# A change to a kernel

A Trainium2 kernel in Tile. Each change is traced through the code before it is run; then its result is given, and at the end why.

## The inputs

From the reference program:

~~~python
D_MODEL = 1024
BATCH = 1
SEQ = 1024
DEPTH = 2
GRID_W = 64
CTX_LEN = 256
N_EVEN = (DEPTH + 1) // 2
N_ODD = DEPTH // 2
D_FF = -(-8 * D_MODEL // (3 * 256)) * 256
RMS_EPS = 1e-6
FOURIER_CH = D_MODEL // 2
FOURIER_GROUPS = 4
FOURIER_GDIM = FOURIER_CH // FOURIER_GROUPS
HY_CH = D_MODEL - FOURIER_CH
HY_ORDER = 2
HY_SHORT = 3
HY_BANDS = 16
HY_EMB = 1 + 2 * HY_BANDS
HY_FILTER_HID = 64
HY_FAST_DECAY = 0.3
HY_SLOW_DECAY = 1.5
HY_DECAY_TARGET = 1e-2
AB_IN = FOURIER_CH + (HY_ORDER + 1) * HY_CH
NA_HEADS = 16
NA_HEAD_DIM = D_MODEL // NA_HEADS
NA_KH_MAX = 8
NA_KW = 16
NA_QCOLS = NA_KW
NA_KCOLS = 2 * NA_KW
kernel_name = "hybrid_fnet_hyena_natten_dit"
_drawn_inputs = setup_inputs
def setup_inputs(seed: int = 0) -> dict:
    key = jax.random.key(seed)
    ks = jax.random.split(key, 26)
    D = D_MODEL
    def nrm(k, shape, s):
        return jax.random.normal(k, shape, jnp.float32) * s
    return {
        "x": nrm(ks[0], (BATCH, SEQ, D), 1.0),
        "c": nrm(ks[1], (BATCH, D), 1.0),
        "ctx": nrm(ks[2], (BATCH, CTX_LEN, D), 1.0),
        "c_ctx": nrm(ks[3], (D,), 1.0),
        "ada_w": nrm(ks[4], (DEPTH, D, 6 * D), 0.5 * D ** -0.5),
        "ada_b": nrm(ks[5], (DEPTH, 6 * D), 0.02),
        "norm1_g": 1.0 + nrm(ks[6], (DEPTH, D), 0.02),
        "norm2_g": 1.0 + nrm(ks[7], (DEPTH, D), 0.02),
        "ffn_w_gate": nrm(ks[8], (DEPTH, D, D_FF), D ** -0.5),
        "ffn_w_up": nrm(ks[9], (DEPTH, D, D_FF), D ** -0.5),
        "ffn_w_down": nrm(ks[10], (DEPTH, D_FF, D), D_FF ** -0.5),
        "ab_w_in": nrm(ks[11], (N_EVEN, D, AB_IN), D ** -0.5),
        "ab_w_out": nrm(ks[12], (N_EVEN, FOURIER_CH + HY_CH, D), D ** -0.5),
        "hy_conv_w": nrm(ks[13], (N_EVEN, HY_SHORT, (HY_ORDER + 1) * HY_CH), HY_SHORT ** -0.5),
        "hy_conv_b": nrm(ks[14], (N_EVEN, (HY_ORDER + 1) * HY_CH), 0.02),
        "hy_f_w1": nrm(ks[15], (N_EVEN, HY_EMB, HY_FILTER_HID), HY_EMB ** -0.5),
        "hy_f_b1": nrm(ks[16], (N_EVEN, HY_FILTER_HID), 0.02),
        "hy_f_freq": 1.0 + nrm(ks[17], (N_EVEN, HY_FILTER_HID), 0.02),
        "hy_f_w2": nrm(ks[18], (N_EVEN, HY_FILTER_HID, HY_FILTER_HID), HY_FILTER_HID ** -0.5),
        "hy_f_b2": nrm(ks[19], (N_EVEN, HY_FILTER_HID), 0.02),
        "hy_f_w3": nrm(ks[20], (N_EVEN, HY_FILTER_HID, 2 * HY_ORDER * HY_CH), HY_FILTER_HID ** -0.5),
        "hy_bias": nrm(ks[21], (N_EVEN, HY_ORDER, HY_CH), 0.5),
        "na_w_qkv": nrm(ks[22], (N_ODD, D, 3 * D), D ** -0.5),
        "na_w_out": nrm(ks[23], (N_ODD, D, D), D ** -0.5),
        "na_rpb": nrm(ks[24], (N_ODD, NA_HEADS, 2 * NA_KH_MAX - 1, 2 * NA_KW - 1), 0.1),
        "final_g": 1.0 + nrm(ks[25], (D,), 0.02),
    }
def setup_inputs(seed=0):
    import zlib
    import numpy as np
    out = dict(_drawn_inputs(seed))
    spreads = {}
    factors = {'norm1_g': 8.0,
     'norm2_g': 6.653,
     'hy_conv_b': 8.0,
     'hy_f_w1': 3.333,
     'hy_f_b1': 8.0,
     'hy_f_freq': 8.0,
     'hy_f_w2': 2.947,
     'hy_f_b2': 8.0,
     'hy_f_w3': 3.165,
     'na_rpb': 8.0,
     'final_g': 2.813}
    for name, (base, spread) in spreads.items():
        noise = np.random.default_rng([zlib.crc32(name.encode()), seed]).standard_normal(out[name].shape)
        drawn = base * np.exp(spread * noise) if base else spread * noise
        out[name] = __import__('jax').numpy.asarray(drawn.astype(out[name].dtype))
    for name, factor in factors.items():
        out[name] = (out[name] * factor).astype(out[name].dtype)
    return out
~~~

## The kernel

This version passes the check below. Parts that the changes do not touch are left out, as marked.

~~~python
import math
from contextlib import ExitStack, nullcontext
import numpy as np
import concourse.bass as bass
import concourse.tile as tile
from concourse import mybir
from concourse.masks import make_identity
F32 = mybir.dt.float32
F32R = mybir.dt.float32r
F16 = mybir.dt.float16
AF = mybir.ActivationFunctionType
ALU = mybir.AluOpType
AX = mybir.AxisListType.X
MUL, ADD, SUB, MAX, MIN = ALU.mult, ALU.add, ALU.subtract, ALU.max, ALU.min
P = 128
D = 1024
KB = D // P
LAT = 1024
# ... lines 19 to 23 left out
PCS = (2, 0, 1)
# ... lines 25 to 29 left out
    return np.ascontiguousarray(a, dtype=np.float32)
# ... lines 31 to 36 left out
def _parts16(x64):
    h = x64.astype(np.float16)
    return h, (x64 - h.astype(np.float64)).astype(np.float16)
# ... lines 40 to 48 left out
def hyena_consts(L):
    f = np.float32
    H = L // 2
# ... lines 52 to 60 left out
    lo = math.log(1e-2) / 1.5
    hi = math.log(1e-2) / 0.3
# ... lines 63 to 69 left out
    pi = math.pi
    ff = [np.cos(pi * ke * l / L), np.cos(pi * ko * l / L), np.sin(pi * ke * l / L), np.sin(pi * ko * l / L)]
    ff[3][0] = np.sin(pi * ko[0] / 2)
    n = np.arange(H)[:, None] + 0.5
    kes = ke.copy()
    kes[0, 0] = L
    vf = [np.cos(pi * ke * n / L), np.cos(pi * ko * n / L), np.sin(pi * kes * n / L), np.sin(pi * ko * n / L)]
    sc = np.ones((1, H))
    sc[0, 0] = 0.5
    vi = [(vf[0] * sc).T, vf[1].T, (vf[2] * sc).T, vf[3].T]
    def fwd(mats, by_freq):
        out = np.zeros((4, nb, P, 2, nb, P), np.float16)
        for i, m in enumerate(mats):
            for j, part in enumerate(_parts16(m)):
                b = part.reshape(nb, P, nb, P)
                out[i, :, :, j] = b.transpose(2, 1, 0, 3) if by_freq else b
        return out.reshape(4, nb, P, 2 * nb * P)
    hw = 256 if H >= 256 else H
    inv = np.zeros((H // hw, 4, P, nb, 512), np.float16)
    for i, m in enumerate(vi):
        off = 0 if hw == 256 else (0, 128, 128, 0)[i]
        for j, part in enumerate(_parts16(m)):
            for h in range(H // hw):
                for fb in range(nb):
                    inv[h, i, :, fb, j * 256 + off:j * 256 + off + hw] = part[fb * P:(fb + 1) * P, h * hw:(h + 1) * hw]
    return dict(za=z[ia].T, zb=z[ib].T, wa=wa, wb=wb, ff=fwd(ff, False), vf=fwd(vf, True), vi=inv)
def folded_consts(hl):
    L, H, Q = LAT, LAT // 2, LAT // 4
    pi = math.pi
    k = np.concatenate([np.arange(0, H, 2), np.arange(1, H, 2)])[None, :].astype(np.float64)
    n = np.arange(Q)[:, None] + 0.5
    ks = k.copy()
    ks[0, 0] = H
# ... lines 103 to 122 stand in the diff
            vi1[:, i, :, :, :, j] = part.reshape(2, 2, P, 2, Q).transpose(3, 0, 2, 1, 4)
# ... lines 124 to 130 stand in the diff
    nb = H // P
    sl = np.concatenate([np.arange(0, H, 2), np.arange(1, H, 2)])
    n = np.arange(H)[:, None].astype(np.float64)
    c = np.cos(2 * math.pi * n * sl[None, :] / L)
    s = np.sin(2 * math.pi * n * sl[None, :] / L)
    return sl, c, s, nb
def make_consts():
    out = {}
    hl, hc = hyena_consts(LAT), hyena_consts(CTX)
    z = np.zeros((66, 640), np.float32)
# ... lines 141 to 143 left out
    for t, h in (("l", hl), ("c", hc)):
        out["win_" + t] = np.stack([h["wa"], h["wb"]], axis=1)
        if t == "c":
            for k in ("ff", "vf", "vi"):
                out[k + "_" + t] = h[k]
    out.update(folded_consts(hl))
    sl, c, s, _ = fourier_consts(LAT)
    s[0, 256:] = s[256, 256:]
    fc = np.zeros((4, P, 2, 2, 256), np.float16)
    for i, m in enumerate((c, s)):
        for e in (0, 1):
            for j, part in enumerate(_parts16(m[:256, e * 256:e * 256 + 256])):
                fc[2 * i + e, :, :, j] = part.reshape(2, P, 256).transpose(1, 0, 2)
    out["fc_l"] = fc.reshape(4, P, 1024)
    _, c, s, _ = fourier_consts(CTX)
    fc = np.zeros((3, 2, P, 256), np.float32)
    for j in range(2):
        ch, sh = _hilo(c)[j], _hilo(s)[j]
# ... lines 162 to 166 left out
    for t, L in (("l", LAT), ("c", CTX)):
        g = np.concatenate([np.cos(cc), np.sin(cc)], axis=1) / math.sqrt(L * P)
        h, lo = _hilo(g)
# ... lines 170 to 185 left out
class Act:
    def __init__(self):
        self.t = {}
    def put(self, part, b, pc, ap):
        self.t[(part, b, pc)] = ap
    def ap(self, part, b, pc):
        if pc > 2:
            return self.t[(part, b, 1)][:, (pc - 3) * 256:(pc - 2) * 256]
        return self.t[(part, b, pc)]
# ... lines 195 to 201 left out
class Builder:
    def __init__(self, ctx, tc, a, out, taps=None, stop=None):
# ... lines 204 to 207 left out
        self.p4 = ent(tc.tile_pool(name="p4", bufs=20))
# ... lines 209 to 212 left out
        self.pw = ent(tc.tile_pool(name="pw", bufs=2))
        self.pp = ent(tc.tile_pool(name="pp", bufs=6, space=bass.MemoryType.PSUM))
        self.pq = ent(tc.tile_pool(name="pq", bufs=2, space=bass.MemoryType.PSUM))
        self.dr = ent(tc.tile_pool(name="dr", bufs=1, space=bass.MemoryType.DRAM))
        self.k = self.mk = self.pk = 0
        self.banks = 8
        self.sq = {}
# ... lines 220 to 224 left out
    def S4(self, dt=F32, w=1024):
        return self.p4.tile([P, w], dt, tag="s4", name=self.nm("s4"))
    def S2(self, dt=F32, w=512):
        return self.p2.tile([P, w], dt, tag="s2", name=self.nm("s2"))
    def G(self, dt=F32, w=512):
        return self.pg.tile([P, w], dt, tag="g", name=self.nm("g"))
    def T(self, dt=F32, w=512):
        self.tk = (getattr(self, "tk", 0) + 1) % 8
        if self.tk >= 6 and self.banks == 8 and not hasattr(self, "od"):
            return self.TK(dt, w)
        return self.pt.tile([P, w], dt, tag="t", name=self.nm("t"))
    def TK(self, dt=F32, w=512):
        return self.pko.tile([P, w], dt, tag="tk", name=self.nm("tk"))
    def PS(self):
        self.pk = (self.pk + 1) % self.banks
        return self.PQ() if self.pk >= 6 else self.pp.tile([P, 512], F32, tag="ps", name=self.nm("ps"))
    def PP(self):
        return self.pp.tile([P, 512], F32, tag="ps", name=self.nm("ps"))
    def PQ(self):
        return self.pq.tile([P, 512], F32, tag="pq", name=self.nm("pq"))
    def C(self, w, dt=F32, p=P):
        return self.cp.tile([p, w], dt, name=self.nm("c"), tag=self.nm("ct"))
    def DR(self, shape):
        return self.dr.tile(shape, F32, name=self.nm("d"), tag=self.nm("dt"))
    def ld(self, out, in_):
        self.last_ld = self.nc.sync.dma_start(out, in_).ins
    def lda(self, out, in_):
        self.nc.scalar.dma_start(out, in_)
    def ldr(self, out, in_):
        self.last_ldr = self.nc.gpsimd.dma_start(out, in_).ins
    def tap(self, name, ap):
        if self.taps is not None and name in self.taps:
# ... lines 257 to 261 left out
    def split(self, src, hi, lo, pool=False):
        nc = self.nc
        self.last_hi = nc.scalar.copy(hi, src).ins
        eng = nc.gpsimd if pool else nc.vector
        eng.tensor_tensor(lo, src, hi.bitcast(F32), SUB)
    def weights(self, src, w=1024, cut=False, keep=None, wide=False, load=None):
        st = self.S4() if wide else self.pw.tile([P, 1024], F32, tag="ws", name=self.nm("ws"))
# ... lines 269 to 271 left out
            hi = self.pw.tile([P, 1024], F32R, tag="wh", name=self.nm("wh"))
            lo = self.pw.tile([P, 1024], F32R, tag="wl", name=self.nm("wl"))
# ... lines 274 to 276 left out
    def mat(self, w, dt=F32R):
        self.mk ^= 1
        return self.pw.tile([P, w], dt, tag=("wh", "wl")[self.mk], name=self.nm("mat"))
    def cmat(self, w, src, view=None, small=False):
        if small:
            st, m = self.S2(F16), self.S2(F32R, w)
            self.ld(view(st[:, :w]) if view else st[:, :w], src)
            self.nc.scalar.copy(m, st[:, :w])
            return m
        st = self.pw.tile([P, w], F16, tag="ws", name=self.nm("cs"))
        self.ld(view(st) if view else st, src)
        m = self.mat(w)
        self.nc.scalar.copy(m, st)
        return m
    def lin(self, wh, wl, off, ks, x, pcs, view=lambda x: x):
        acc = {pc: self.PS() for pc in pcs}
# ... lines 293 to 300 left out
    def new_act(self, pcs=PCS, wide=True, blocks=range(KB)):
        act = Act()
        for pc in (0, 1):
            for b in blocks if pc in pcs else ():
                if wide:
                    t = self.S4(F32R)
                    act.put(0, b, pc, t[:, :512])
                    act.put(1, b, pc, t[:, 512:])
                else:
                    act.put(0, b, pc, self.S2(F32R))
                    act.put(1, b, pc, self.S2(F32R))
        if 2 in pcs:
            bl = list(blocks)
            for i in range(0, len(bl), 2):
                for part in (0, 1):
                    t = self.S2(F32R)
                    for j in range(2):
                        act.put(part, bl[i + j], 2, t[:, j * 256:(j + 1) * 256])
        return act
# ... lines 320 to 333 left out
        self.ada = {(l, c): self.C(48) for l in (0, 1) for c in (0, 1)}
# ... lines 335 to 364 left out
    def load_cond(self, conds=(0, 1), wide=True):
        self.cond = []
        for nme in [("c", "c_ctx")[i] for i in conds]:
            t = self.S4() if wide else None
            t = [t[:, :512], t[:, 512:]] if wide else [self.S2(), self.S2()]
            for j, x in enumerate(t):
                self.ld(x, self.a[nme][:, j * 512:(j + 1) * 512].partition_broadcast(P))
                self.nc.scalar.activation(x, x, AF.Silu)
            self.cond.append(t)
# ... lines 374 to 406 left out
        if pc not in self.sq:
# ... lines 408 to 411 left out
    def rms_begin(self, pc, accs=None, c0=0):
# ... lines 413 to 415 left out
        ps = self.PS() if self.banks == 8 else self.PQ()
# ... lines 417 to 425 left out
    def rms_end(self, pc, c, copy=True):
# ... lines 427 to 431 left out
        ps = self.PS() if self.banks == 8 else self.PQ()
# ... lines 433 to 446 left out
        hi, lo = act.ap(0, b, pc), act.ap(1, b, pc)
# ... lines 448 to 450 left out
        for pc, r in zip(pcs, self.rms(pcs)):
# ... lines 452 to 482 left out
        for sq, c0, cw in (("l", 0, 512), ("c", 512, 128)):
# ... lines 484 to 496 left out
        self.frg, self.rn, self.kap = {}, {}, {}
    def filter_raw(self, sq, raws, os=(0, 1)):
# ... lines 499 to 533 left out
    def filter_sum(self, sq, o, raw):
# ... lines 535 to 555 left out
        ps = self.PS()
        for cb in range(4):
            for s in (0, 1):
                self.mm(ps[:, cb * 2:cb * 2 + 1], accs[s][:, cb * P:(cb + 1) * P], self.ones[:, 0:1], s == 0, s == 1)
        nrm, rn, kap = self.C(4), self.C(4), self.C(4)
# ... lines 561 to 564 left out
        self.rn[(sq, o)], self.kap[(sq, o)] = rn, kap
    def filter_spectrum(self, sq, o, raw):
# ... lines 567 to 599 left out
        nxt = next(ops)
        for i in (0, 1, 2, 3):
            cls, eo = i % 2, i // 2
            accs = [self.PS() for _ in range(nb)]
            for b in range(nb):
# ... lines 605 to 609 left out
                nxt = next(ops)
# ... lines 611 to 619 left out
            if i == 0:
                for j in (0, 1):
                    self.mm(fpi[0:2, :], one, fh[j][0:1, :], False, j == 1)
                    for fb in range(nb):
                        sb = fb // 2 if sq == "l" else 2
                        self.mm(accs[fb], self.sgn[0:1, sb * P:(sb + 1) * P], fh[j][0:1, :], False, j == 1)
            for fb in range(nb):
                if i < 2:
                    self.frg[(sq, o, cls, fb)] = self.DR([3 if i == 0 and fb == 0 else 2, P, HC])
                d = self.frg[(sq, o, cls, fb)]
                t = fr0 if i == 0 and fb == 0 else self.S2()
                nc.scalar.copy(t, accs[fb])
                self.ld(d[eo], t)
                if i == 0 and fb == 0:
# ... lines 634 to 636 left out
        for _ in tot:
            pass
    def short_conv(self, acc, hb):
# ... lines 640 to 643 left out
        for pc in (0, 1, 2):
            w = WID[pc]
            t = self.S2()
            z[pc] = t
            nc.scalar.activation(t[:, :w], acc[pc][:, :w], AF.Identity, scale=w1, bias=bb)
            nc.vector.scalar_tensor_tensor(t[:, 1:w], acc[pc][:, 0:w - 1], w0, t[:, 1:w], op0=MUL, op1=ADD)
            nc.vector.scalar_tensor_tensor(t[:, 0:w - 1], acc[pc][:, 1:w], w2, t[:, 0:w - 1], op0=MUL, op1=ADD)
# ... lines 651 to 657 stand in the diff
        self.pd = [self.DR([P, 1280]) for _ in range(4)]
        self.xd = [[self.DR([P, 1280]) for _ in range(4)] for _ in range(2)]
        self.ab = {"l": [None] * 4, "c": [None] * 4}
# ... lines 661 to 672 stand in the diff
                    w = WID[pc]
                    nc.scalar.copy(t[:, :w], acc[pc][:, :w])
                    self.ld(self.pd[nb][:, pc * 512:pc * 512 + w], t[:, :w])
                continue
            hb = nb - 4
            z = self.short_conv(acc, hb)
            if hb < 8:
                for pc in PCS:
                    w = WID[pc]
                    self.ld(self.xd[hb // 4][hb % 4][:, pc * 512:pc * 512 + w], z[pc][:, :w])
            else:
                cb = hb - 8
                t = self.S4()
                for h in (0, 1):
                    x, y = (z[h][:, :256], z[1 - h][:, 256:][:, ::-1])
                    nc.vector.tensor_tensor(t[:, h * 256:h * 256 + 256], x, y, ADD)
                    nc.gpsimd.tensor_tensor(t[:, 512 + h * 256:768 + h * 256], x, y, SUB)
                self.ab["l"][cb] = t
                t = self.S2(F32, 256)
                nc.vector.tensor_tensor(t[:, :128], z[2][:, :128], z[2][:, 128:256][:, ::-1], ADD)
                nc.gpsimd.tensor_tensor(t[:, 128:], z[2][:, :128], z[2][:, 128:256][:, ::-1], SUB)
                self.ab["c"][cb] = t
    def turned(self, PS, src, c0):
        ps = PS()
        for cb in range(4):
            self.nc.tensor.transpose(ps[:, cb * P:(cb + 1) * P], src[cb][:, c0:c0 + P], self.ident)
        hi, lo = self.S2(F32R), self.S2(F32R)
        self.split(ps, hi, lo)
        return hi, lo
    def spectrum(self, PS, x, m, c0, lo):
        ps = PS()
        n = len(x)
        for b, (xh, xl) in enumerate(x):
            mh, ml = m[:, c0 + b * P:c0 + (b + 1) * P], m[:, c0 + lo + b * P:c0 + lo + (b + 1) * P]
            self.mm(ps, mh, xh, b == 0, False)
            self.mm(ps, mh, xl, False, False)
            self.mm(ps, ml, xh, False, b == n - 1)
        return ps
    def filtered(self, sq, o, cls, fb, spec, put):
        nc = self.nc
        d = self.frg[(sq, o, cls, fb)]
# ... lines 714 to 717 left out
        if cls == 0 and fb == 0:
            fr2 = self.S2()
            self.ld(fr2, d[2])
        c, s = spec
        for kind, (x0, x1, op) in enumerate((((c, fr), (s, g), SUB), ((c, g), (s, fr2), ADD))):
            t0, t1 = self.T(), self.T()
# ... lines 724 to 726 left out
            self.split(t0, *put(kind))
    def hyena_ctx(self, o, y):
        nc, a = self.nc, self.a
        PS = self.PQ
        rn, kap = self.rn[("c", o)], self.kap[("c", o)]
        tr = [self.turned(PS, self.ab["c"], s * P) for s in (0, 1)]
        yield
        Y = {}
        for cls in (0, 1):
# ... lines 736 to 745 stand in the diff
              for _, _, i in mats}
        for cb in range(4):
            for part, fi, i in mats:
                m = ms[i]
                yh, yl = (q[:, cb * P:(cb + 1) * P] for q in Y[(0, i) if i < 2 else (1, i - 2)])
                self.mm(acc[cb], yh, m[:, 0:256], fi == 0 and part == 0, False)
                self.mm(acc[cb], yh, m[:, 256:512], False, False)
                self.mm(acc[cb], yl, m[:, 0:256], False, fi == 1 and part == 1)
        yield
        for cb in range(4):
            ab = self.ab["c"][cb]
            xt = self.S2(F32, 256)
            self.ld(xt, self.xd[o][cb][:, 1024:])
            t = self.T()
            nc.vector.scalar_tensor_tensor(t[:, :256], ab, kap[:, cb:cb + 1], acc[cb], op0=MUL, op1=ADD)
            self.hy_back(t[:, :256], rn[:, cb:cb + 1], xt, ab[:, :P], ab[:, P:], o, y, cb, ((2, 0, False), (2, P, True)))
            if cb % 2:
                yield
    def hy_back(self, t, r, xt, a, b, o, y, cb, places):
        nc = self.nc
        w = t.shape[-1] // 2
        v = self.T()[:, :2 * w]
        nc.gpsimd.tensor_tensor(v[:, :w], t[:, :w], t[:, w:], ADD)
        nc.gpsimd.tensor_tensor(v[:, w:], t[:, :w], t[:, w:], SUB)
        nc.vector.scalar_tensor_tensor(v[:, :w], v[:, :w], r, xt[:, :w], op0=MUL, op1=MUL)
        nc.vector.scalar_tensor_tensor(v[:, w:], v[:, w:], r, xt[:, w:][:, ::-1], op0=MUL, op1=MUL)
        if o == 0:
# ... lines 773 to 778 stand in the diff
                hi, lo = hi[:, ::-1], lo[:, ::-1]
            self.split(v[:, i * w:(i + 1) * w], hi, lo)
    def hyena(self, o, y):
        nc, a = self.nc, self.a
        PS, Q = self.PS, 256
        ab = self.ab["l"]
        rn, kap = self.rn[("l", o)], self.kap[("l", o)]
# ... lines 786 to 834 stand in the diff
        forward(0, 3)
        yield
        inverse(acc, a["vi_l0"][0, 1], Y[(1, 0, 0)], 1, False, True)
        ev = []
        for cb in range(4):
# ... lines 840 to 854 stand in the diff
        base = []
        for cb in range(4):
            t = self.S4()
            base.append(t)
            nc.vector.tensor_tensor(t[:, :512], ev[cb], acc[cb], ADD)
            nc.vector.tensor_tensor(t[:, 512:], ev[cb], acc[cb], SUB)
            v = ab[cb].rearrange("p (s h c) -> p h s c", s=2, h=2)
            for h in (0, 1):
                x = halves(t[:, h * 512:h * 512 + 512])
                nc.vector.scalar_tensor_tensor(x, v[:, h], kap[:, cb:cb + 1], x, op0=MUL, op1=ADD)
# ... lines 865 to 894 stand in the diff
                self.mm(o, src[0][:, sl], cg[:, :256], True, False)
                self.mm(o, src[1][:, sl], cg[:, :256], False, False)
                self.mm(o, src[0][:, sl], cg[:, 256:], False, True)
            k = len(bs)
# ... lines 899 to 912 stand in the diff
        H = oe.shape[-1]
        nc.scalar.copy(so[:, :H], oo)
        lo, hi = raw
# ... lines 916 to 921 left out
        nc.vector.tensor_tensor(hi_v[:, 0, 0:hh], ev[:, 1, :], ov[:, 1, :], ADD)
        nc.vector.tensor_copy(hi[:, 0:1], mid)
    def fourier_alt(self, pe, q, qn, g):
# ... lines 925 to 936 stand in the diff
            self.ld(p1, self.pd[g][:, 512:1024])
            pe, po, e, d = self.T(), self.T(), self.T(), self.T()
            rv = p1[:, 1:][:, ::-1]
            nc.vector.tensor_tensor(pe[:, 1:], p0[:, 1:], rv, ADD)
            nc.vector.tensor_tensor(pe[:, 0:1], p0[:, 0:1], p1[:, 0:1], ADD)
            nc.gpsimd.tensor_tensor(po[:, 1:], p0[:, 1:], rv, SUB)
            self.fourier_alt(pe, q, qn, g)
            nc.vector.tensor_tensor(q[:, g:g + 1], q[:, g:g + 1], qn[:, g:g + 1], SUB)
            er, dr = pe[:, Q + 1:][:, ::-1], po[:, Q + 1:][:, ::-1]
            nc.vector.tensor_copy(e[:, 0:1], pe[:, 0:1])
            nc.vector.tensor_tensor(e[:, 1:Q], pe[:, 1:Q], er, ADD)
            nc.vector.tensor_tensor(e[:, Q:Q + 1], p0[:, 0:1], p1[:, 0:1], SUB)
            nc.vector.tensor_tensor(e[:, Q + 1:], pe[:, 1:Q], er, SUB)
            nc.vector.memset(d[:, 0:1], 0.0)
            nc.vector.tensor_tensor(d[:, 1:Q], po[:, 1:Q], dr, SUB)
            nc.vector.tensor_copy(d[:, Q:Q + 1], po[:, Q:Q + 1])
# ... lines 953 to 987 stand in the diff
                if i == 0:
                    for j in (0, 1):
# ... lines 990 to 1008 stand in the diff
            p = self.S2(F32, 256)
            self.ld(p, self.pd[g][:, 1024:])
            t = self.T(F32, 384)
# ... lines 1012 to 1018 left out
            nc.vector.tensor_tensor(pm[:, 0:1], p[:, 0:1], p[:, H:H + 1], SUB)
            self.fourier_alt(pe, q, qn, g)
            hi, lo = self.S2(F32R, 384), self.S2(F32R, 384)
# ... lines 1022 to 1027 stand in the diff
                self.mm(ps[:, :256], xh, m[:, :256], i == 0, False)
                self.mm(ps[:, :256], xl, m[:, :256], False, False)
                self.mm(ps[:, :256], xh, m[:, 256:], False, i == 2)
            nc.vector.tensor_tensor(q[:, g:g + 1], q[:, g:g + 1], qn[:, g:g + 1], SUB)
            self.mm(ps[:, 256:257], cgf, q[:, g:g + 1], True, True)
            nc.vector.tensor_copy(mid[:, g:g + 1], ps[:, 256:257])
            raw = self.S2(F32, 256)
            self.fourier_raw(ps[:, 0:P], ps[:, P:256], (raw[:, :P], raw[:, P:]), mid[:, g:g + 1])
            self.split(raw, y.ap(0, g, 2), y.ap(1, g, 2))
            yield
    def out_proj(self, wname, y, groups, h, l, m, after):
        nc, a = self.nc, self.a
        todo = [nb for pcs in groups for nb in range(KB)]
        ready = []
        def fetch():
            if todo:
                ready.append(self.weights(a[wname][todo.pop(0)]))
        fetch()
        for pcs in groups:
            for nb in range(KB):
                wh, wl = ready.pop(0)
                fetch()
                acc = self.lin(wh, wl, 0, range(KB), y, pcs)
                for pc in pcs:
# ... lines 1052 to 1066 left out
        self.X, self.raw = {}, {}
# ... lines 1068 to 1124 left out
        wh, wl = self.weights(src, wide=wide)
        return {"A11": (wh[:, :512], wl[:, :512]), "A12": (wh[:, 512:], wl[:, 512:])}
    def wino_weights(self, src, done=None, half=None):
# ... lines 1128 to 1135 left out
        else:
            for x in src:
                st.append(self.pw.tile([P, 1024], F32, tag="ws", name=self.nm("ws")))
# ... lines 1139 to 1142 left out
            wh = self.pw.tile([P, 1024], F32R, tag="wh", name=self.nm("wh"))
            wl = self.pw.tile([P, 1024], F32R, tag="wl", name=self.nm("wl"))
# ... lines 1145 to 1156 left out
        s3, s4 = self.T(), self.T()
# ... lines 1158 to 1172 left out
        def snap(ps, tile=tile):
# ... lines 1174 to 1180 left out
        pc = self.PS()
# ... lines 1182 to 1206 left out
        s.w, s.whole = w, False
        s.to(2)
        return s
    def ffn(self, l, u, h, hs, second, after, keep=None, begun={}):
# ... lines 1211 to 1243 left out
        def finish(i, gate):
            up = self.res
# ... lines 1246 to 1256 left out
        for i in range(NFB // 2):
            g, up = begun.get((i, 0)), begun.get((i, 1))
# ... lines 1259 to 1270 left out
            if up is None:
                up = Steps(self.wino_steps(w, self.TK))
# ... lines 1273 to 1299 left out
    def down(self, l, bops, sops, hidc, hs, h, todo, after, keep):
# ... lines 1301 to 1303 left out
        self.banks = 6
# ... lines 1305 to 1344 left out
        raw = {"A11": (0, 0), "A12": (1, 0), "A22": (1, 1)}
# ... lines 1346 to 1349 left out
        for p, (ak, bk, r, pc, final) in enumerate(seq):
            acc = sets[p % 2]
            late = []
            for i in range(n2):
# ... lines 1354 to 1358 left out
                if ak in raw:
                    k, q = raw[ak]
                    src = w[2 * i + k, q]
                else:
                    src = sops[i][ak]
# ... lines 1364 to 1373 left out
            for j in range(4):
                halves = l == 1 and p == 6 and j == 3
# ... lines 1376 to 1400 left out
                wh, wl = (self.pw.tile([P, 1024], F32R, tag=g, name=self.nm(g)) for g in ("wh", "wl"))
# ... lines 1402 to 1417 left out
        self.banks = 8
# ... lines 1419 to 1447 left out
        nc.gpsimd.partition_all_reduce(m2, m1, channels=P, reduce_op=bass.bass_isa.ReduceOp.max)
# ... lines 1449 to 1452 left out
    def attn_prep(self, pr, u):
# ... lines 1454 to 1457 left out
        def lin(wh, wl, pc, acc, view=lambda x: x):
# ... lines 1459 to 1466 left out
        def value(c):
            st = self.T()
            w = 512 if c < 4 else 256
            if c < 4:
                src = self.vd[0:LAT].rearrange("(g r w) c -> r w g c", g=4, r=4)
# ... lines 1472 to 1483 left out
        acc = {}
        wk = self.aw
        for pc in (0, 1, 2):
# ... lines 1487 to 1498 left out
        nxt = None
        for pc in (0, 1):
            for i, s in enumerate(lin(*wq, pc, acc, by_chunk)):
                if i == 3:
                    value(len(vt))
                if pc == 1 and i == 3 and pr < 7:
                    nxt = self.weights(a["wk"][pr + 1])
# ... lines 1506 to 1528 left out
        self.banks = 6
# ... lines 1530 to 1547 left out
        self.banks = 8
        for _ in prep:
# ... lines 1550 to 1579 left out
        pc = self.T()
# ... lines 1581 to 1587 left out
        for src, n in ((pc, 4), (bias[0], 3), (bias[1], 3)):
# ... lines 1589 to 1627 left out
        ps = self.PS()
# ... lines 1629 to 1632 left out
        nc.vector.scalar_tensor_tensor(ol, ps, self.vsi, oh.bitcast(F32), op0=MUL, op1=SUB)
# ... lines 1634 to 1644 left out
        tiles = []
# ... lines 1646 to 1650 left out
    def run(self):
# ... lines 1652 to 1660 left out
        def drain(g):
            for _ in g:
                pass
        xs, rs = {}, {}
        def norms():
# ... lines 1666 to 1702 left out
            for k, (b, pc) in enumerate(seq):
                if pc == 0:
                    u.t.update(self.new_act(pcs=(0, 1), blocks=(b,)).t)
# ... lines 1706 to 1712 left out
        next(mlp)
        ada1 = self.ada_first()
        next(ada1)
        next(fr)
        next(ng)
        drain(mlp)
        for _ in range(8):
            next(ada1)
        with self.tc.issue_after(self.clamp), self.tc.issue_after(self.sin):
            next(fr)
        for i, _ in enumerate(fr):
            next(ada1, None)
            if i in (0, 4):
                next(ng)
        drain(ada1)
        fr = self.filter_raw("l", raws["l"], (1,))
        for i, _ in enumerate(self.filter_spectrum("l", 0, raws["l"][0])):
            if i >= 2:
                next(fr, None)
            if i >= 7:
# ... lines 1733 to 1747 stand in the diff
        self.banks = 6
        y = Act()
        def ctx_chain():
            y.t.update(self.new_act(pcs=(2,), blocks=range(4)).t)
            yield from self.fourier_ctx(y)
            yield from self.hyena_ctx(0, None)
# ... lines 1754 to 1771 stand in the diff
        h = Act()
        u = None
        def load_h(pcs):
            for pc in pcs:
                for b, t in enumerate(self.load_x(pc)):
                    h.put(0, b, pc, t)
        uf = Act()
        hs0 = [self.DR([P, 1280]) for _ in range(KB)]
        hs1 = [self.DR([P, 1280]) for _ in range(KB)]
        def spill(h, hs, pcs):
            for pc in pcs:
                for b in range(KB):
                    self.ldr(hs[b][:, pc * 512:pc * 512 + WID[pc]], h.ap(0, b, pc))
        rest = []
        def after1(pcs):
            spill(h, hs0, pcs)
            if 0 in pcs:
                uf.t.update(self.new_act(pcs=(2,)).t)
                rs = self.rms(pcs)
# ... lines 1791 to 1795 left out
            else:
                rest.append(self.rms((1,))[0])
# ... lines 1798 to 1818 left out
        for i, _ in enumerate(self.values(u1)):
# ... lines 1820 to 1822 left out
        def load_o(b, pcs, load=None):
# ... lines 1824 to 1868 left out
        for i, _ in enumerate(first_part(1)):
            if i == 2:
                c = self.rms_begin(0)
            if i == 5:
                first = self.wino_first(h2, 1, 3, self.rms_end(0, c))
# ... lines 1874 to 1876 left out
        drain(self.wino_pair(1, 0, 0, sums, self.G))
# ... lines 1878 to 1981 left out
~~~

## The check

Each version is built for the chip and then run in the instruction-level simulator with its race detector on. The run must end, and the outputs must be finite and agree with the reference within bounds. A version can fail by a data race, a semaphore race, a deadlock, NaN or inf, wrong values, a read of memory that it has not written, or a refusal by the build. The simulator fills memory that was never written with NaN and refuses most reads of bytes that still belong to an earlier tile. Tile gives a tile its slot at its first write; tiles of one tag take their slots in the order in which the code first writes them, while other ready work may be reordered; a deadlock over slots is found when the kernel is built.

## Change 1, to the kernel above

~~~diff
--- before.py
+++ after.py
@@ -103,20 +103,19 @@
     even = (np.cos(2 * pi * k * n / L), np.sin(2 * pi * ks * n / L))
     m = np.concatenate([np.arange(Q), H - 1 - np.arange(Q)])[:, None] + 0.5
     sign = np.where(np.arange(H) < Q, 1.0, -1.0)[:, None]
+    whole = (np.cos(2 * pi * k * m / L), np.sin(2 * pi * ks * m / L) * sign)
     ko = 2.0 * np.arange(H)[None, :] + 1
     odd = (np.cos(pi * ko * m / L) * sign, np.sin(pi * ko * m / L))
     sc = np.ones((1, H))
     sc[0, 0] = 0.5
     out = {}
-    vf0 = np.zeros((4, P, 2, 2, 2, P), np.float16)
-    vf1 = np.zeros((2, 4, P, 2, 4, P), np.float16)
+    vf = np.zeros((2, 2, 4, P, 2, 4, P), np.float16)
     vi0 = np.zeros((2, 2, P, 2, 2, Q), np.float16)
     vi1 = np.zeros((2, 2, 2, P, 2, 2, Q), np.float16)
     for i in (0, 1):
-        for j, part in enumerate(_parts16(even[i])):
-            vf0[:, :, i, j] = part.reshape(2, P, 4, P).transpose(2, 1, 0, 3)
-        for j, part in enumerate(_parts16(odd[i])):
-            vf1[i, :, :, j] = part.reshape(4, P, 4, P).transpose(2, 1, 0, 3)
+        for c, mat in enumerate((whole[i], odd[i])):
+            for j, part in enumerate(_parts16(mat)):
+                vf[c, i, :, :, j] = part.reshape(4, P, 4, P).transpose(2, 1, 0, 3)
         for j, part in enumerate(_parts16((even[i] * sc).T)):
             vi0[:, i, :, :, j] = part.reshape(2, 2, P, Q).transpose(0, 2, 1, 3)
         for j, part in enumerate(_parts16(odd[1 - i].T)):
@@ -124,7 +123,7 @@
     ff = hl["ff"].reshape(4, 4, P, 2, H).copy()
     for i in (0, 2):
         ff[i] = ff[i][..., k[0].astype(int)]
-    return dict(ff_l=ff.reshape(4, 4, P, 1024), vf_l0=vf0.reshape(4, P, 1024), vf_l1=vf1.reshape(2, 4, P, 1024),
+    return dict(ff_l=ff.reshape(4, 4, P, 1024), vf_l=vf.reshape(2, 2, 4, P, 1024),
                 vi_l0=vi0.reshape(2, 2, P, 1024), vi_l1=vi1.reshape(2, 2, 2, P, 1024))
 def fourier_consts(L):
     H = L // 2
@@ -651,7 +650,7 @@
         nc.vector.scalar_tensor_tensor(z[1][:, 0:1], acc[0][:, 511:512], w0, z[1][:, 0:1], op0=MUL, op1=ADD)
         nc.vector.scalar_tensor_tensor(z[0][:, 511:512], acc[1][:, 0:1], w2, z[0][:, 511:512], op0=MUL, op1=ADD)
         return z
-    def in_proj(self, u, fill, late):
+    def in_proj(self, u, fill, then):
         nc, a = self.nc, self.a
         self.cw = self.C(48)
         self.ld(self.cw, a["conv"])
@@ -661,12 +660,13 @@
         order = [0, 1, 2, 3, 4, 5, 6, 7, 8, 9, 12, 13, 14, 15, 10, 11]
         for n, nb in enumerate(order):
             wh, wl = self.weights(a["w_in"][nb])
+            if n == 15:
+                next(then)
             acc = self.lin(wh, wl, 0, range(KB), u, PCS)
-            if n > 4:
-                next(late, None)
-            for g, n in fill:
+            for g, n, later in fill:
                 for _ in range(n):
-                    next(g, None)
+                    with self.tc.high_priority(offset=-later):
+                        next(g, None)
             if nb < 4:
                 for pc in PCS:
                     t = self.S2()
@@ -736,10 +736,12 @@
             spec = [self.spectrum(PS, [tr[s]], self.cmat(2 * P, self.a["vf_c"][i, 0]), 0, P)
                     for i, s in ((cls, cls), (2 + cls, 1 - cls))]
             def put(kind):
-                Y[(kind, cls)] = self.S2(F32R), self.S2(F32R)
+                t = self.S4(F32R)
+                Y[(kind, cls)] = t[:, :512], t[:, 512:]
                 return Y[(kind, cls)]
             self.filtered("c", o, cls, 0, spec, put)
             yield
+        yield
         acc = [t[:, j:j + 256] for t in (PS(), PS()) for j in (0, 256)]
         mats = [(part, fi, i) for part, fams in ((0, (0, 3)), (1, (1, 2))) for fi, i in enumerate(fams)]
         ms = {i: self.cmat(512, a["vi_c"][0, i, :, 0:1], lambda t: t.rearrange("p (f c) -> p f c", c=512))
@@ -773,6 +775,8 @@
             nc.vector.tensor_tensor(a, v[:, :w], v[:, w:], ADD)
             nc.gpsimd.tensor_tensor(b, v[:, :w], v[:, w:], SUB)
             return
+        if (0, 4 + cb, places[0][0]) not in y.t:
+            y.t.update(self.new_act(pcs=(0, 1), wide=False, blocks=(4 + cb,)).t)
         for i, (pc, off, rev) in enumerate(places):
             hi, lo = (y.ap(p, 4 + cb, pc)[:, off:off + w] for p in (0, 1))
             if rev:
@@ -786,49 +790,32 @@
         tr, Y = {}, {}
         def halves(x):
             return x.rearrange("p (s c) -> p s c", s=2)
-        def fold(k):
-            f = []
-            for t in ab:
-                v = t.rearrange("p (s h c) -> p h s c", s=2, h=2)
-                f.append(self.S2())
-                nc.vector.tensor_tensor(halves(f[-1]), v[:, 0], v[:, 1], (ADD, SUB)[k])
-            for s in (0, 1):
-                for b in (0, 1):
-                    tr[(k, s, b)] = self.turned(PS, f, s * Q + b * P)
-        def plain(s, b):
-            tr[(2, s, b)] = self.turned(PS, ab, s * 512 + b * P)
         def forward(cls, fb):
-            if cls == 0:
-                m = self.cmat(1024, a["vf_l0"][fb])
-                spec = [self.spectrum(PS, [tr[(fb // 2, s, b)] for b in (0, 1)], m, s * 512, 256) for s in (0, 1)]
-            else:
-                spec = [self.spectrum(PS, [tr[(2, 1 - i, b)] for b in range(4)], self.cmat(1024, a["vf_l1"][i, fb]), 0, 512)
-                        for i in (0, 1)]
+            spec = [self.spectrum(PS, [tr[((cls + i) % 2, b)] for b in range(4)], self.cmat(1024, a["vf_l"][cls, i, fb]), 0, 512)
+                    for i in (0, 1)]
             def put(kind):
                 key = (kind, cls, fb // 2)
                 if key not in Y:
                     Y[key] = (self.S4(F32R), self.S4(F32R))
                 return [q[:, (fb % 2) * 512:(fb % 2) * 512 + 512] for q in Y[key]]
             self.filtered("l", o, cls, fb, spec, put)
-        def inverse(acc, src, y, part, first, last):
-            m = self.cmat(1024, src)
+        def inverse(acc, src, y, part, first, last, cbs=range(4)):
+            m = src if src.dtype == F32R else self.cmat(1024, src)
             sl = slice(part * Q, part * Q + Q)
-            for cb in range(4):
+            for cb in cbs:
                 for f in (0, 1):
                     yh, yl = (q[:, f * 512 + cb * P:f * 512 + (cb + 1) * P] for q in y)
                     mh, ml = m[:, f * 512:f * 512 + Q], m[:, f * 512 + Q:f * 512 + 512]
                     for k, (x, c) in enumerate(((yh, mh), (yh, ml), (yl, mh))):
                         nc.tensor.matmul(acc[cb][:, sl], x, c, start=first and f == 0 and k == 0,
                                          stop=last and f == 1 and k == 2, skip_group_check=True)
-        fold(0)
-        yield
-        forward(0, 0)
-        yield
-        forward(0, 1)
-        yield
-        fold(1)
-        forward(0, 2)
-        yield
+        for b in range(4):
+            for s in (0, 1):
+                tr[(s, b)] = self.turned(PS, ab, s * 512 + b * P)
+        yield
+        for fb in (0, 1, 2):
+            forward(0, fb)
+            yield
         acc = [PS() for _ in range(4)]
         inverse(acc, a["vi_l0"][0, 0], Y[(0, 0, 0)], 0, True, False)
         yield
@@ -840,15 +827,10 @@
             ev.append(self.S2())
             nc.scalar.copy(ev[cb], acc[cb])
         yield
-        for s in (1, 0):
-            for b in range(4):
-                plain(s, b)
-                if b % 2:
-                    yield
+        forward(1, 0)
+        yield
         acc = [PS() for _ in range(4)]
         inverse(acc, a["vi_l0"][1, 0], Y[(0, 0, 1)], 0, True, False)
-        yield
-        forward(1, 0)
         yield
         inverse(acc, a["vi_l0"][1, 1], Y[(1, 0, 1)], 1, False, True)
         yield
@@ -865,30 +847,38 @@
         for fb in (1, 2):
             forward(1, fb)
             yield
-        for h in (0, 1):
-            acc = [PS() for _ in range(4)]
-            for fp in (0, 1):
-                for part in (0, 1):
-                    inverse(acc, a["vi_l1"][h, part, fp], Y[(1 - part, 1, fp)], part, fp == 0 and part == 0, fp == 1)
-                    yield
-                if h == 0 and fp == 0:
-                    forward(1, 3)
-                    yield
+        def back(h, cb):
             up, down = ((0, 768), (512, 256))[h]
-            for cb in range(4):
-                xt = self.S2()
-                self.ld(xt[:, :Q], self.xd[o][cb][:, up:up + Q])
-                self.ld(xt[:, Q:], self.xd[o][cb][:, down:down + Q])
-                t = self.T()
-                nc.vector.tensor_tensor(t, acc[cb], base[cb][:, h * 512:h * 512 + 512], ADD)
-                self.hy_back(t, rn[:, cb:cb + 1], xt, ab[cb][:, h * Q:h * Q + Q], ab[cb][:, 512 + h * Q:768 + h * Q], o, y, cb,
-                             ((up // 512, up % 512, False), (down // 512, down % 512, True)))
+            xt = self.S2()
+            self.ld(xt[:, :Q], self.xd[o][cb][:, up:up + Q])
+            self.ld(xt[:, Q:], self.xd[o][cb][:, down:down + Q])
+            t = self.T()
+            nc.vector.tensor_tensor(t, acc[cb], base[cb][:, h * 512:h * 512 + 512], ADD)
+            self.hy_back(t, rn[:, cb:cb + 1], xt, ab[cb][:, h * Q:h * Q + Q], ab[cb][:, 512 + h * Q:768 + h * Q], o, y, cb,
+                         ((up // 512, up % 512, False), (down // 512, down % 512, True)))
+        acc = [PS() for _ in range(4)]
+        steps = [(fp, part) for fp in (0, 1) for part in (0, 1)]
+        for fp, part in steps:
+            if (fp, part) == (1, 0):
+                forward(1, 3)
+                yield
+            inverse(acc, a["vi_l1"][0, part, fp], Y[(1 - part, 1, fp)], part, fp == 0 and part == 0, fp == 1)
+            yield
+        for cb in range(4):
+            back(0, cb)
+        acc = [PS() for _ in range(4)]
+        ms = [self.cmat(1024, a["vi_l1"][1, part, fp]) for fp, part in steps]
+        for cb in range(4):
+            for m, (fp, part) in zip(ms, steps):
+                inverse(acc, m, Y[(1 - part, 1, fp)], part, fp == 0 and part == 0, fp == 1, (cb,))
+            back(1, cb)
             yield
     def channels(self, src, cg, off, n):
-        dh, dl = self.S2(F32R, n * P), self.S2(F32R, n * P)
+        t = self.S4(F32R) if n > 2 else self.S2(F32R, 2 * n * P)
+        dh, dl = t[:, :n * P], t[:, n * P:]
         for b0 in range(0, n, 2):
             bs = range(b0, min(b0 + 2, n))
-            ps = self.PQ()
+            ps = self.PS() if self.banks == 8 else self.PQ()
             for b in bs:
                 o = ps[:, (b - b0) * 256:(b - b0) * 256 + 256]
                 sl = slice(b * P, (b + 1) * P)
@@ -899,14 +889,13 @@
             v = ps.rearrange("p (b c) -> p b c", c=256)[:, :k, off:off + P]
             self.split(v, *(t[:, b0 * P:(b0 + k) * P].rearrange("p (b c) -> p b c", c=P) for t in (dh, dl)))
         return dh, dl
-    def fourier_begin(self, sq):
+    def fourier_begin(self, sq, cg):
         nc, a = self.nc, self.a
-        cg = self.S2(F32R)
         self.ldr(cg[:, :256], a["cg_" + sq][0])
         self.ldr(cg[:, 256:], a["cg_" + sq][1])
         cgf = self.S2(F32, P)
         self.ld(cgf, a["cgf_" + sq])
-        return cg, cgf, self.C(4), self.C(4), self.C(4)
+        return cgf, self.C(4), self.C(4), self.C(4)
     def fourier_raw(self, oe, oo, raw, mid):
         nc = self.nc
         so = self.T()
@@ -925,12 +914,16 @@
         pv = pe.rearrange("p (a t) -> p t a", t=2)
         self.nc.vector.tensor_reduce(q[:, g:g + 1], pv[:, 0], axis=AX, op=ADD)
         self.nc.vector.tensor_reduce(qn[:, g:g + 1], pv[:, 1], axis=AX, op=ADD)
-    def fourier(self):
+    def fourier(self, y):
         nc, a = self.nc, self.a
         Q = 256
-        cg, cgf, q, qn, mid = self.fourier_begin("l")
+        cg = self.S2(F32R)
+        cgf, q, qn, mid = self.fourier_begin("l", cg)
         row = self.S2(F32R, Q)
         self.ldr(row, a["sgn"][:, 768:1024])
+        mats = [self.S4(F16, 2048) for _ in range(2)]
+        for i in range(4):
+            self.ldr(mats[i // 2][:, i % 2 * 1024:i % 2 * 1024 + 1024], a["fc_l"][i])
         def begin(g):
             p0, p1 = self.S2(), self.S2()
             self.ld(p0, self.pd[g][:, 0:512])
@@ -953,35 +946,33 @@
             nc.vector.tensor_tensor(d[:, Q + 1:], po[:, 1:Q], dr, ADD)
             prs = []
             for src in (e, d):
-                hi, lo = self.S2(F32R), self.S2(F32R)
-                self.split(src, hi, lo)
-                prs.append((hi, lo))
+                t = self.S4(F32R)
+                prs.append((t[:, :512], t[:, 512:]))
+                self.split(src, *prs[-1])
             m = self.S2(F32R, 4)
             self.split(pe[:, Q:Q + 1], m[:, 0:1], m[:, 2:3])
             return prs, m
-        nxt = begin(0)
-        yield
-        for g in range(4):
-            prs, m = nxt
+        def channels(prs, m, g):
             ae, ao = (self.channels(x, cg, off, 4) for x, off in zip(prs, (0, P)))
-            ps = self.PQ()
+            ps = self.PS()
             for k, (x, c) in enumerate(((0, 0), (2, 0), (0, 256))):
                 self.mm(ps[0:1, :256], m[:, x:x + 1], cg[:, c:c + 256], k == 0, k == 2)
             self.mm(ps[:, 256:257], cgf, q[:, g:g + 1], True, True)
             am = self.S2(F32R, 256)
             self.split(ps[0:1, :P], am[0:1, :P], am[0:1, P:])
             nc.vector.tensor_copy(mid[:, g:g + 1], ps[:, 256:257])
-            if g < 3:
-                nxt = begin(g + 1)
-            yield
-            bank = self.PQ(), self.PQ()
+            return ae, ao, am
+        def positions(ae, ao, am, g):
+            bank = self.PS(), self.PS()
             for i in range(4):
                 x, k = (ae, ao)[i // 2], i % 2
                 o = bank[i // 2][:, k * Q:k * Q + Q]
-                t = self.cmat(1024, a["fc_l"][i])
                 for b in (0, 1):
+                    t = self.S2(F32R)
+                    c = i % 2 * 1024 + b * 512
+                    nc.scalar.copy(t, mats[i // 2][:, c:c + 512])
                     sl = slice((2 * k + b) * P, (2 * k + b + 1) * P)
-                    ch, cl = (t[:, b * 512 + j * Q:b * 512 + j * Q + Q] for j in (0, 1))
+                    ch, cl = t[:, :Q], t[:, Q:]
                     self.mm(o, x[0][:, sl], ch, b == 0, False)
                     self.mm(o, x[1][:, sl], ch, False, False)
                     self.mm(o, x[0][:, sl], cl, False, b == 1 and i > 0)
@@ -990,19 +981,22 @@
                         self.mm(o, am[0:1, j * P:j * P + P], row[0:1, :], False, j == 1)
             raw = self.S2(), self.S2()
             self.fourier_raw(*bank, raw, mid[:, g:g + 1])
+            y.t.update(self.new_act(pcs=(0, 1), wide=True, blocks=(g,)).t)
             for pc in (0, 1):
-                hi, lo = self.S2(F32R), self.S2(F32R)
-                self.split(raw[pc], hi, lo)
-                self.ldr(self.yd[g][pc][:, :512], hi.bitcast(F32))
-                self.ldr(self.yd[g][pc][:, 512:], lo.bitcast(F32))
+                self.split(raw[pc], y.ap(0, g, pc), y.ap(1, g, pc))
+        first = second = None
+        for t in range(6):
+            if second:
+                positions(*second, t - 2)
+            second = channels(*first, t - 1) if first else None
+            first = begin(t) if t < 4 else None
             yield
     def fourier_ctx(self, y):
         nc, a = self.nc, self.a
         H = P
-        cg, cgf, q, qn, mid = self.fourier_begin("c")
-        mats = []
+        cg, *mats = (self.S2(F32R) for _ in range(4))
+        cgf, q, qn, mid = self.fourier_begin("c", cg)
         for i in range(3):
-            mats.append(self.S2(F32R))
             self.ldr(mats[i][:, :256], a["fc_c"][i, 0])
             self.ldr(mats[i][:, 256:], a["fc_c"][i, 1])
         for g in range(4):
@@ -1022,6 +1016,7 @@
             self.split(t, hi, lo)
             ae, ao, am = (self.channels((hi[:, b * P:(b + 1) * P], lo[:, b * P:(b + 1) * P]), cg, off, 1)
                           for b, off in enumerate((0, P, 0)))
+            yield
             ps = self.PQ()
             for i, (xh, xl) in enumerate((ae, am, ao)):
                 m = mats[i]
@@ -1733,15 +1728,14 @@
                 next(ng)
         weave(self.filter_spectrum("l", 1, raws["l"][1]), (ng, 1))
         drain(ng)
-        self.load_cond()
+        self.load_cond(wide=False)
         ada = (x for m in (2, 3, 4, 5) for x in self.ada_group(0, m, (0, 1), "s2"))
         filt = (x for g in (self.filter_raw("c", raws["c"]), self.filter_spectrum("c", 0, raws["c"][0]),
                             self.filter_spectrum("c", 1, raws["c"][1])) for x in g)
         for i in range(8):
             self.tap(f"u{i}", u.ap(0, i, 0))
-        self.yd = [[self.DR([P, 1024]) for _ in (0, 1)] for _ in range(4)]
-        self.banks = 6
-        self.in_proj(u, ((filt, 1), (ada, 2)), self.fourier())
+        hy0 = self.hyena(0, None)
+        self.in_proj(u, ((filt, 1, 0), (ada, 2, 400)), hy0)
         drain(ada)
         for _ in filt:
             pass
@@ -1754,18 +1748,15 @@
             y.t.update(self.new_act(pcs=(2,), blocks=range(4, 8)).t)
             yield from self.hyena_ctx(1, y)
         cc = ctx_chain()
-        for _ in self.hyena(0, None):
+        for _ in hy0:
             next(cc, None)
-        y.t.update(self.new_act(pcs=(0, 1), wide=False, blocks=range(4, 8)).t)
+        fl = self.fourier(y)
         for i, _ in enumerate(self.hyena(1, y)):
             next(cc, None)
+            if i > 13:
+                next(fl, None)
         drain(cc)
-        for pc in (0, 1):
-            for g in range(4):
-                t = self.S4(F32R)
-                self.ldr(t.bitcast(F32), self.yd[g][pc])
-                y.put(0, g, pc, t[:, :512])
-                y.put(1, g, pc, t[:, 512:])
+        drain(fl)
         for b in range(8):
             self.tap(f"yl{b}", y.ap(0, b, 0))
             self.tap(f"yc{b}", y.ap(0, b, 2))
~~~

### Trace

1. The hunks in order.
 - `folded_consts`: `vf` [2,2,4,P,2,4,P] replaces `vf0` and `vf1`, returned as `vf_l`.
 - `in_proj`: `then` is stepped at `n == 15`; fills are 3-tuples under `high_priority(offset=-later)`.
 - `hyena_ctx`: Y moves from tag s2 to s4, plus one bare yield.
 - `hy_back`: `y` tiles are created on demand.
 - `hyena`: no fold; `tr` is keyed (s, b); the last half keeps four mats `ms` and goes column block by column block.
 - `channels`: one tile instead of two, and `PS` when banks are 8.
 - `fourier`: takes `y`, `mats` in s4, three-deep pipeline, PSUM from `PS`.
 - `fourier_ctx`: one more yield.
 - `run`: `load_cond(wide=False)`, no `yd`, banks stay 8 in `in_proj`, and `fl` is stepped when `i > 13`.

2. Constants. Does the unfolded table match the data? In `ab`, columns 0..255 hold z[n]±z[L-1-n]. Columns 256..511 of the difference hold z[512+j]-z[511-j], which is the negated difference at m=511-j. `whole` gives cosine no sign (sums) and sine `* sign` (differences). Even frequencies pair cosine with sums and sine with differences. `tr[((cls + i) % 2, b)]` gives s=0,1 for cls 0 and s=1,0 for cls 1, and the latter equals the old `(2, 1 - i)`. The row `ks[0,0] = H` gives sin(pi*m), and for m = H-(n+.5) the two negations cancel, as the old plus fold had it. The layout [fb, p, j, b, P] has low parts at 512, as `spectrum(..., 0, 512)` reads. Values close.

3. `in_proj`. The inner `n` shadows the outer one, but `if n == 15` is tested before the inner loop and `enumerate` resets it. Blocks 12..15 run at n=10..13, so all four `ab["l"]` exist at n=15. The first hyena step only transposes them and reads no `xd`. S4 there: u holds 8 blocks x 2 = 16, `ab` 4, total 20 of 20. Moving `cond` to s2 removes two more.

4. S2 at that point: u for pc 2 holds 8, `tr` 16, `cond` 4, `ab["c"]` 4, hence 32 plus temporaries. The `p2` size is in a line left out, so this total cannot be tested. The removed fourier state (cg, cgf, row, prs, channel pairs) lived in the same tag during the same phase, so the growth is limited but not proven to be free.

5. Yields of the new `hyena`: #0 transposes; #1-3 forward; #4 inverse; #5 forward(0,3); #6 ev; #7 forward(1,0); #8, #9 inverses; #10, #11 forward; #12, #13 inverses; #14 forward(1,3); #15, #16 inverses; #17-20 the column blocks. That is 21. `ctx_chain` has 8 + 7 + 7 = 22. `in_proj` takes #0, so `for _ in hy0` makes 20 calls; two more at i=0,1 of `hyena(1)` end the chain's yields and i=2 finishes it. Thus the two PQ accumulators of `hyena_ctx` never overlap `fl`, which starts at i=14.

6. Mats. `ms` takes four mats: "wh" 2 and "wl" 2, all slots of these two tags. At #17 of `hy0` the chain makes call 17, which is class 0 of `hyena_ctx(1)`, and that calls `cmat(2 * P, ...)`. Does this lock? That write waits until block 3's matmuls have read `ms`. The filtered T tiles wait with it, and `back(1, 1)` writes its T tile after those in code order. The matmuls of blocks 1..3 need only `acc[1..3]`: the pp tag has 6 slots, the four new accumulators fit, and the chain takes only PQ. They need no T, S2 or mat, so they can run ahead; `ms` is then released and the context mats follow. The circle is open. In `hyena(1)` `positions` copies into s2, so nothing else takes a mat.

7. S4 in `hy0`. At #11: ab 4, base 4, Y of class 1 is 8, total 16. Context Y reaches 4 by call 11: 20 of 20. Earlier, ab 4 + two class-0 halves 8 = 12. At #17 base[0] is gone: 15 + 2. It fits.

8. S4 in `hyena(1)`. Here `hy_back` with o=1 does not write `ab`, whose last read is in base. So base 4 + Y 8 = 12.
 - i=14: mats 2, prs 2: 16.
 - i=15: ae/ao 2, then the old prs is free and the next taken: 18.
 - i=16: y(0) replaces ae(0), then ae(1) makes 20, prs(1) leaves, prs(2) makes 20.
 - i=17: base[0] leaves (19); y(1) swaps; each channel result swaps with its prs tile; begin(3) asks for 21.

 The second prs tile therefore waits for base[1].

9. Does that wait close a circle? base[1] is released by `back(1, 1)`. It needs acc[1] (pp), `xt` (s2), and T tiles; y's s2 tiles already exist. The stalled split holds one T tile, `d`. No s4 tile is needed before the release. At i=18 the count is 10 + 2 + 4 + 2 + 2 = 20, y(2) replaces ae(2), and ae(3) waits for base[2], released by `back(1, 2)` before `positions(3)` in code. The stalled channels hold PQ only, which hyena does not use with banks 6. The `ps = self.PS()` of the middle row depends on `m`, `cg` and `q`, not on ae, so pp order is not blocked. It is a stall and no deadlock.

10. PSUM. At i=15,16 hyena's acc holds 4 of pp; at i=16 `bank` takes 2, total 6; the `ps` afterwards follows their release by `fourier_raw`. In the last half `start` is true only for (0,0), f=0, k=0. The Trainium skill's PSUM page says `first_mm` clears the bits of the whole bank on the written quadrants, so part 1's first write overwrites. The order of steps in each bank is unchanged.

11. New operands. `mats` are F16 2048 wide = 4096 bytes, the s4 size. `fc_l` is [.., b, j, 256], so `c = i % 2 * 1024 + b * 512` with halves at 0 and 256 is right. `cg` loads stay on GpSimd. `am` is read only in row 0, which is written. `fourier_begin` returns four names and both callers unpack four. `(0, 4 + cb, places[0][0])` is absent at h=0 (pc 0), present at h=1 (pc 1), and pc 2 is put before `hyena_ctx(1)`. `y.t` gets blocks 0..3 at t=2..5 (i=16..19), and `drain(fl)` precedes the reads.

12. Weighing. Values, names and PSUM close. The riskiest access is `cmat` under the held `ms`; it closes on the matmuls of blocks 1..3 needing only six-slot pp. Next is s4 at i=17, closed by `back(1, 1)`, which takes no s4. What remains open is the s2 total at n=15 and the negative priority offset, on which no printed line shows a fault. A pass is expected.

Verdict before the run: it passes the check (chance of passing: 72 in 100).

### Result

The version passed the check.

## Why change 1 passed

A near version deadlocked:

~~~text
DeadlockException: Deadlock detected!
Tile s4_967_3619 (needed by I-3621, InstTensorTensor from kernel.py::689) is waiting for a slot of tag 's4' of pool 'p4' (bufs=20); all of that tag's slots are held by s4_364_1128, s4_365_1129, s4_380_1190, s4_381_1191, s4_411_1281, s4_412_1282, s4_427_1339, s4_428_1340, s4_461_1422, s4_462_1423, s4_481_1492, s4_482_1493, s4_505_1568, s4_506_1569, s4_526_1638, s4_527_1639, s4_534_1672, s4_535_1677, s4_921_3353, s4_944_3484.
Tile mat_1101_4201 (needed by I-4202, InstTensorCopy from kernel.py::288) is waiting for a slot of tag 'wl' of pool 'pw' (bufs=2); all of that tag's slots are held by mat_1059_4086, wl_1015_3886.
[cut]
~~~

From that version to this one:

~~~diff
--- before.py
+++ after.py
@@ -1729,5 +1729,5 @@
         weave(self.filter_spectrum("l", 1, raws["l"][1]), (ng, 1))
         drain(ng)
-        self.load_cond()
+        self.load_cond(wide=False)
         ada = (x for m in (2, 3, 4, 5) for x in self.ada_group(0, m, (0, 1), "s2"))
         filt = (x for g in (self.filter_raw("c", raws["c"]), self.filter_spectrum("c", 0, raws["c"][0]),
~~~

The tightest place is the s4 tag at `n == 15` of `in_proj`. The modulated input `u` holds 8 blocks x 2 = 16 slots until the last `lin`, and `ab["l"]` needs 4, which makes 20 of `bufs=20`. `next(then)` stands before that last `lin`, so `turned` must read all four `ab` tiles first.

The near version differs only in `self.load_cond()`, whose wide form puts one s4 tile each for `c` and `c_ctx` on top: 16 + 2 + 4 = 22.

The message fits. Sixteen paired holders, then `s4_534_1672` and `s4_535_1677` (likely the conditioning tiles), then `s4_921_3353` and `s4_944_3484` (likely `ab` 0 and 1). The waiting `s4_967_3619`, a TensorTensor, is likely the third `ab` tile. `u` is freed only by the last `lin`, whose banks come in code order after those of `turned`, which waits for `ab`. The conditioning tiles can live until the fill of `n == 15`, which comes behind `next(then)`; the body of `ada_group` is not printed. The `wl` wait likely follows from this.

`self.load_cond(wide=False)` moves both into four s2 tiles. The deciding rule, first-write slot order per tag with build-time detection, comes from the stated check; `bufs=20` comes from code and message. No program was built for the near version.

On a chip. No chip run of this version is shown, and a pass in the simulator leaves that open.

The trace in hindsight. The forecast was right. Step 3 decided it: "total 20 of 20" with `cond` in s2. Adding the two wide tiles gives 22, which is the near version's failure. Steps 5 to 9 recount correctly: 21 and 22 yields, 20 calls in `hy0`, and a demand of 21 at i=17 that the release of base[1] meets. Step 12 ranked `cmat` and i=17 as riskiest and left out the s4 sum at `n == 15`, the one a near version broke. Step 4 rested on a left-out `p2` size. The pass settles the s2 total and the negative priority offset for this build.

To carry over. When a consumer is stepped inside the loop that still holds its input tiles, add up the slots of each tag at that step, counting long-lived tiles such as conditioning vectors that may be freed only after that step.
